# A change to a kernel

A Trainium2 kernel in Tile. Each change is traced through the code before it is run; then its result is given, and at the end why.

## The inputs

From the reference program:

~~~python
D_MODEL = 2048
BATCH = 1
SEQ = 512
DEPTH = 2
EPS = 1e-6
GRID_W = 64
HEAD_DIM = 128
ATTN_HEADS = D_MODEL // 256
KV_HEADS = max(1, ATTN_HEADS // 4)
ATTN_WIDTH = ATTN_HEADS * HEAD_DIM
KV_WIDTH = KV_HEADS * HEAD_DIM
Q_BLOCK = 128
ROPE_THETA = 10000.0
ROPE_HALF = HEAD_DIM // 2
LRU_WIDTH = D_MODEL // 2
LRU_BLOCKS = 8
LRU_BLOCK = LRU_WIDTH // LRU_BLOCKS
LRU_C = 8.0
CONV_W = 4
CONV_PAD = (2, 1)
EVEN_IN = ATTN_WIDTH + 2 * KV_WIDTH + ATTN_WIDTH + 2 * LRU_WIDTH
EVEN_MIX = ATTN_WIDTH + LRU_WIDTH
MLSTM_HEADS = 8
MLSTM_V_DIM = D_MODEL // MLSTM_HEADS
MLSTM_QK_DIM = MLSTM_V_DIM // 2
MLSTM_WIDTH = MLSTM_HEADS * MLSTM_V_DIM
MLSTM_QK_WIDTH = MLSTM_HEADS * MLSTM_QK_DIM
MLSTM_CHUNK = 128
N_GATE_SETS = 4
ODD_IN = 2 * MLSTM_QK_WIDTH + 3 * MLSTM_WIDTH + N_GATE_SETS * MLSTM_HEADS
N_EVEN = (DEPTH + 1) // 2
N_ODD = DEPTH // 2
kernel_name = 'hybrid_gqa_rglru_mlstm_encoder'
~~~

The reference program's inputs, by name, type and shape:

~~~text
x: float32 [1, 512, 2048]
norm_gain: float32 [2, 2048]
final_gain: float32 [2048]
even_w_in: float32 [1, 2048, 4608]
even_w_out: float32 [1, 2048, 2048]
q_norm_gain: float32 [1, 128]
k_norm_gain: float32 [1, 128]
conv_w: float32 [1, 4, 1024]
conv_b: float32 [1, 1024]
lru_wa: float32 [1, 2, 8, 128, 128]
lru_ba: float32 [1, 2, 1024]
lru_wx: float32 [1, 2, 8, 128, 128]
lru_bx: float32 [1, 2, 1024]
lru_lambda: float32 [1, 2, 1024]
odd_w_in: float32 [1, 2048, 8224]
odd_gate_bias: float32 [1, 4, 8]
odd_norm_gain: float32 [1, 2048]
odd_w_out: float32 [1, 2048, 2048]
~~~

## The kernel

This version passes the check below. Parts that the changes do not touch are left out, as marked.

~~~python
from collections import deque
from contextlib import ExitStack
import numpy as np
import concourse.bacc as bacc
import concourse.bass as bass
import concourse.tile as tile
from concourse import mybir
from concourse.bass_utils import run_bass_kernel_spmd
F32 = mybir.dt.float32
F32R = mybir.dt.float32r
I32 = mybir.dt.int32
AF = mybir.ActivationFunctionType
ALU = mybir.AluOpType
AX = mybir.AxisListType
P = 128
S = 512
D = 2048
NT = S // P
KT = D // P
NCH = KT // 2
EPS = 1e-6
# ... lines 22 to 27 stand in the diff
PB_GF = 136
PB_COLS = 152
class Builder:
    def __init__(self, ctx, tc, a):
        self.tc, self.nc, self.a = tc, tc.nc, a
# ... lines 33 to 35 left out
        self.wp = ent(tc.tile_pool(name="wts", bufs=3))
        self.wq = ent(tc.tile_pool(name="wops", bufs=4))
        self.sp = ent(tc.tile_pool(name="slots", bufs=NSLOT))
        self.hp = ent(tc.tile_pool(name="halves", bufs=8))
        self.mp = ent(tc.tile_pool(name="small", bufs=4))
        self.bank = ent(tc.tile_pool(name="bulk", bufs=4, space=mem.PSUM))
        self.aux = ent(tc.tile_pool(name="aux", bufs=4, space=mem.PSUM))
        self.dp = ent(tc.tile_pool(name="dram", bufs=1, space=mem.DRAM))
        self.lanes = [deque(), deque()]
        self.later = deque()
        self.ts = None
        self.held = False
        self.uid = 0
    def name(self, s):
        self.uid += 1
        return f"{s}{self.uid}"
    def slot(self, s, dt=F32):
        return self.sp.tile([P, SLOT], dt, tag="slot", name=self.name(s))
    def slot2(self, s, dt=F32):
        return self.slot(s, dt)[:, 0:1024].rearrange("p (a b) -> p a b", a=2)
    def half(self, s, dt=F32):
        return self.hp.tile([P, 512], dt, tag="half", name=self.name(s))
    def psum(self, s, dt=F32):
        return self.aux.tile([P, 512], dt, tag="aux", name=self.name(s))
    def small(self, n, s, bufs=4):
# ... lines 61 to 63 left out
    def add(self, lane, gen):
        self.lanes[lane].append(gen)
    def pump(self, lane, n=1):
        q = self.lanes[lane]
        while n > 0 and q:
# ... lines 69 to 73 left out
    def drain_until(self, lane, cond):
        while not cond():
            assert self.lanes[lane], "nothing left to wait for"
            self.pump(lane)
# ... lines 78 to 104 left out
    def log1p_exp_neg_abs(self, x, n):
# ... lines 106 to 109 left out
        nc.scalar.activation(e, ab, AF.Exp, scale=-1.0)
# ... lines 111 to 120 left out
    def split(self, h, l, x):
        self.nc.scalar.copy(h, x)
        self.nc.vector.tensor_sub(l, x, h.bitcast(F32))
# ... lines 124 to 127 left out
    def tr_split(self, oh, ol, xh, xl, view=None):
        for src, dst, eng in ((xh, oh, self.nc.scalar.copy), (xl, ol, self.nc.vector.tensor_copy)):
# ... lines 130 to 135 left out
    def mm3(self, out, ah, al, bh, bl, start=True, stop=True):
        self.mm(out, ah, bh, start=start, stop=False)
        self.mm(out, ah, bl, start=False, stop=False)
        self.mm(out, al, bh, start=False, stop=stop)
    def load_consts(self):
# ... lines 141 to 147 left out
        ps = self.psum("warm")
        for _ in range(12):
            self.mm(ps[:, 0:P], self.ones, self.ones, start=True, stop=True)
        self.rcol = self.const([P, NT], "rcol")
        self.rB = self.const([P, S], "rB")
        self.r2 = self.const([P, NT], "r2")
# ... lines 154 to 170 left out
    def emit_load(self, i):
        if i >= len(self.steps) or i in self.raw:
            return
        g, c = self.steps[i]
        if g.get("ld"):
            g["ld"](c)
        raw = self.wp.tile([P, 2, 512], F32, tag="raw", name=self.name("raw"))
        if g["lay"] in ("W7", "last"):
            r4 = raw.rearrange("p a (j f) -> p (a j) f", j=2)
            k = 2 * g["order"][c]
            self.nc.sync.dma_start(out=r4, in_=g["w"][k * P:(k + 4) * P, :].rearrange("(j p) f -> p j f", p=P))
            if g["lay"] == "last":
                self.raw[i], self.raw[i + 1] = r4, None
                return
            s = self.w7_sums(r4)
            for j in range(2):
                self.raw[i + j] = r4[:, 2 * j:2 * j + 2, :], s[:, j]
            return
        if i == 0:
            for j in range(2):
                self.nc.sync.dma_start(out=self.xraw[0][:, j, :], in_=self.a["xT"][j * P:(j + 1) * P, :])
# ... lines 192 to 198 stand in the diff
        g, c = self.steps[i]
        if i == 0:
            self.first_split(g)
            return
        if g.get("pre"):
            g["pre"](c)
# ... lines 205 to 210 stand in the diff
        wh = self.wq.tile([P, 2, 512], F32R, tag="wh", name=self.name("wh"))
        wl = self.wq.tile([P, 2, 512], F32R, tag="wl", name=self.name("wl"))
        if g["lay"] == "last":
            wh, wl = (t.rearrange("p a (j f) -> p (a j) f", j=2) for t in (wh, wl))
        self.split(wh, wl, raw)
        self.wsp[i] = (wh, wl)
    def first_split(self, g):
        raw = self.raw.pop(0)
        wh = self.wq.tile([P, 2, 512], F32R, tag="wh", name=self.name("wh"))
        wl = self.wq.tile([P, 2, 512], F32R, tag="wl", name=self.name("wl"))
        for part in g["first"]():
            self.split(wh[:, part, :], wl[:, part, :], raw[:, part, :])
        self.wsp[0] = (wh, wl)
    def bulk_mm(self, g, ps, xs, ws, b, c):
        (xh, xl), (wh, wl) = xs, ws
        f = slice(b * P, (b + 1) * P)
        for j in range(2):
            st = c == 0 and j == 0
            sp = c == NCH - 1 and j == 1
            if g["lay"] == "T":
                self.mm3(ps.rearrange("p (t s) -> p t s", t=2), wh[:, j, f], wl[:, j, f], xh[:, j], xl[:, j], st, sp)
            else:
                t, h = b // 2, slice(b % 2 * P, b % 2 * P + P)
                self.mm3(ps, xh[:, j, t, h], xl[:, j, t, h], wh[:, j, :], wl[:, j, :], st, sp)
    def ahead(self, i, loads, splits):
# ... lines 236 to 242 stand in the diff
        self.steps = [(g, c) for g in groups for c in range(NCH)]
        self.raw, self.wsp = {}, {}
        self.nload = self.nsplit = 0
        self.ahead(0, 2, 1)
        i = 0
# ... lines 248 to 253 stand in the diff
            while self.later:
                self.evac_later()
            if g["lay"] == "last":
                self.run_last(g, i)
                i += NCH
                continue
            for c in range(NCH):
                self.ahead(i, 3, 2)
                g["c"] = c
                ws = self.wsp.pop(i)
                for b in range(4):
                    if c == 0:
                        g["ps"][b] = self.bank.tile([P, 512], F32, tag="bulk", name=self.name("bk"))
                    self.bulk_mm(g, g["ps"][b], g["x"](c), ws, b, c)
                    if c < NCH - 1 and (b == 1 or b == 3 and g.get("busy")):
                        self.pump(0)
                if c == NCH - 1:
                    for b in range(4):
                        g["evac"](b, g["ps"][b])
                    if g.get("after"):
                        g["after"]()
                    self.pump(0)
                self.pump(1)
# ... lines 277 to 286 stand in the diff
            po.tensor_tensor(out=s[:, :, q, :], in0=x, in1=y, op=op)
        return s
    def w7_ops(self, raw, s):
        wh = self.wq.tile([P, 8, P], F32R, tag="wh", name=self.name("wh"))
        wl = self.wq.tile([P, 8, P], F32R, tag="wl", name=self.name("wl"))
# ... lines 292 to 297 stand in the diff
        ts = self.slot("ts")[:, 0:1024].rearrange("p (q s) -> p q s", q=4)
        po.tensor_tensor(out=ts[:, 0, :], in0=x[:, 1, 0, :], in1=x[:, 0, 0, :], op=ALU.subtract)
        po.tensor_tensor(out=ts[:, 2, :], in0=x[:, 1, 1, :], in1=x[:, 1, 0, :], op=ALU.subtract)
        po.tensor_tensor(out=ts[:, 1, :], in0=x[:, 1, 1, :], in1=ts[:, 0, :], op=ALU.subtract)
        po.tensor_tensor(out=ts[:, 3, :], in0=x[:, 0, 1, :], in1=ts[:, 1, :], op=ALU.subtract)
        bh, bl = self.ops7("b")
        self.split(*(b.rearrange("p (t j) s -> p t j s", t=2) for b in (bh, bl)), x)
        ops = {"B": (bh, bl)}
        self.ts_split()
        self.ts = ops, ts
        if not later:
            self.ts_split()
        return ops
    def ts_split(self):
        if self.ts:
            (ops, ts), self.ts = self.ts, None
            ops["T"] = self.ops7("t")
            self.split(*ops["T"], ts)
    def ops7(self, n):
        return [self.slot(n + w, F32R)[:, 0:1024].rearrange("p (q s) -> p q s", q=4) for w in "hl"]
    def cols7(self, ps, b, hf):
        p4 = ps.rearrange("p (q s) -> p q s", q=4)
        return p4[:, 0:2, :] if b == 3 else p4[:, 1:3, :] if hf else p4[:, 0:4:3, :]
    def run_w7(self, g, i):
        beside = g["f"] % 2 == 0
        pool, tag = (self.bank, "bulk") if beside else (self.aux, "aux")
        if not beside:
            self.drain_until(0, lambda: not self.held)
        ps = [None] * 4
        def product(n, c):
            a, kind, q, b, hf = self.W7[n]
            wh, wl = self.wsp[i + c]
            xh, xl = g["x"](c)[kind]
            out = self.cols7(ps[b], b, hf)
            xh, xl = (t[:, q, :].rearrange("p (q s) -> p q s", q=2) for t in (xh, xl))
            last = c == NCH - 1 and (b == 3 or hf == 1)
            self.mm3(out, wh[:, a, :], wl[:, a, :], xh, xl, c == 0 and hf == 0, last)
        for c in range(NCH):
            self.ahead(i + c, 4, 3)
            if c == 0:
                ps = [pool.tile([P, 512], F32, tag=tag, name=self.name("s7")) for _ in range(4)]
            for n in range(7):
                product(n, c)
            if c == NCH - 1:
                self.later.extend((g, b, ps[b]) for b in ((0, 1, 3, 2) if g.get("plain") else (1, 2, 3, 0)))
            self.wsp.pop(i + c)
            if c < NCH - 1:
                self.evac_later()
            if beside and c % 3 == 1:
# ... lines 347 to 352 stand in the diff
            (self.w7_plain if g.get("plain") else self.w7_evac)(g, b, ps)
    def w7_plain(self, g, b, ps):
        v = self.nc.vector
# ... lines 356 to 375 stand in the diff
        x = self.xres[g["f"]].rearrange("p f (t h s) -> p (f t) h s", t=2, h=2)
        p0, p1 = self.cols7(ps, b, 0), self.cols7(ps, b, 1)
        if b == 0:
            u = self.half("w7u")
            self.nc.scalar.copy(u, ps)
            u0, u1 = self.cols7(u, 0, 0), self.cols7(u, 0, 1)
            po.tensor_tensor(out=x[:, 0], in0=x[:, 0], in1=u0, op=ALU.add)
            v.tensor_add(u1, u0, u1)
            po.tensor_tensor(out=x[:, 1:4], in0=x[:, 1:4], in1=u1.unsqueeze(1).to_broadcast([P, 3, 2, P]),
                             op=ALU.add)
            g["evac"]()
        elif b == 1:
            v.tensor_add(x[:, 2:4], x[:, 2:4], p1.unsqueeze(1).to_broadcast([P, 2, 2, P]))
            v.tensor_add(x[:, 0], x[:, 0], p0)
        elif b == 2:
            v.tensor_add(x[:, 1:4:2], x[:, 1:4:2], p1.unsqueeze(1).to_broadcast([P, 2, 2, P]))
            v.tensor_add(x[:, 1], x[:, 1], p0)
        else:
            v.tensor_add(x[:, 2], x[:, 2], p0)
class Layer1(Builder):
    def x_load(self, src):
        def f(c):
            t = self.slot2("xr")
# ... lines 399 to 405 left out
    def x_split(self, c, lst, goff):
        for _ in self.x_parts(c, lst, goff):
            pass
    def x_parts(self, c, lst, goff):
        nc = self.nc
        raw = self.xraw.pop(c)
        h, l = self.slot2("xh", F32R), self.slot2("xl", F32R)
        for j in range(2):
            k = 2 * c + j
            gcol = self.pb[:, goff + k:goff + k + 1]
            nc.scalar.activation(h[:, j, :], raw[:, j, :], AF.Copy, scale=gcol)
            nc.vector.scalar_tensor_tensor(out=l[:, j, :], in0=raw[:, j, :], scalar=gcol,
                                           in1=h[:, j, :].bitcast(F32), op0=ALU.mult, op1=ALU.subtract)
            yield j
        lst.append(tuple(t.rearrange("p j (t s) -> p j t s", t=2) for t in (h, l)))
        for j in range(2):
            self.square_acc(raw[:, j, :], raw[:, j, :], c == 0 and j == 0)
    def x7_split(self, c, lst, goff):
        raw = self.xraw.pop(c)
        xg = self.slot2("xg")
# ... lines 426 to 429 left out
        lst.append(self.x7_ops(xg, c < NCH - 1))
# ... lines 431 to 439 left out
    def row_rsqrt(self, dst, tiles, more=None):
# ... lines 441 to 443 left out
        for i, tt in enumerate(tiles):
# ... lines 445 to 450 left out
    def stats_gen(self):
# ... lines 452 to 454 left out
        yield
        self.rope_tables()
        yield
        self.lam_prep()
        yield
    def row_bcast(self, col, n):
        scr = self.dp.tile([NT, P], F32, tag=n, name=n)
        self.nc.sync.dma_start(out=scr.rearrange("t p -> p t"), in_=col)
        self.nc.sync.dma_start(out=self.rB.rearrange("p (t q) -> p t q", t=NT), in_=scr.partition_broadcast(P))
    def stats2(self):
        v = self.nc.vector
        ms = self.row_rsqrt(self.r2, range(NT))
        v.tensor_mul(self.ms2, ms, self.r2)
        v.tensor_scalar(out=self.r2s, in0=self.r2, scalar1=SCALE, scalar2=None, op0=ALU.mult)
        self.row_bcast(self.r2, "rscr2")
# ... lines 470 to 529 left out
        for tt in range(NT):
# ... lines 531 to 537 left out
        for tt in range(NT):
# ... lines 539 to 568 left out
        for tt in range(NT + 2):
# ... lines 570 to 674 left out
    def lru_gen(self, i):
# ... lines 676 to 678 left out
        hl, wh, wl = [None] * 2, [None] * 2, [None] * 2
        rr, ii = [None] * 2, [None] * 2
        def conv(j):
# ... lines 682 to 684 left out
            nc.scalar.activation(xc[:, j, :], xp[:, j, 0:512], AF.Identity,
                                 bias=pb[:, PB_CB + b:PB_CB + b + 1],
                                 scale=pb[:, PB_CW + 4 * b:PB_CW + 4 * b + 1])
# ... lines 688 to 754 left out
    def mix_split(self, c):
        for ln in (0, 1):
            if c not in self.mixed:
                self.drain_until(ln, lambda: c in self.mixed or not self.lanes[ln])
# ... lines 759 to 770 left out
    def out1_evac(self, f):
        def evac():
            self.nc.sync.dma_start(
                out=self.x2d[2 * f * P:(2 * f + 2) * P, :].rearrange("(j p) s -> p j s", p=P),
                in_=self.xres.pop(f))
        return evac
class Layer2(Layer1):
    def gates_load(self):
        nc = self.nc
        raw = self.half("wgr").rearrange("p (k f) -> p k f", k=KT)
# ... lines 781 to 787 left out
    def gates_gen(self, g0):
        nc, v = self.nc, self.nc.vector
        self.held = True
        ps = self.psum("gt")
        out = ps.rearrange("p (t s) -> p t s", t=2)
        for c in range(NCH):
            while g0.get("c", -1) < c:
                yield
            xh, xl = g0["x"](c)
            for j in range(2):
                w = self.wg[c // 4][:, (2 * c + j) % 8, :]
                self.mm(out, w, xh[:, j], start=c + j == 0, stop=False)
                self.mm(out, w, xl[:, j], start=False, stop=c == NCH - 1 and j == 1)
            yield
        self.stats2()
        yield
        gt = self.half("gtT")
        nc.scalar.copy(gt[0:64], ps[0:64, :])
        self.held = False
        yield
        ps = self.psum("gt")
        for tt in range(NT):
            self.tr(ps[:, tt * 64:(tt + 1) * 64], gt[0:64, tt * P:(tt + 1) * P], self.ident[0:64, 0:64])
        raw = self.half("gtr")[:, 0:256].rearrange("p (t f) -> p t f", t=NT)
# ... lines 812 to 814 left out
        for tt in range(NT):
            v.scalar_tensor_tensor(out=g[:, tt, :], in0=g[:, tt, :], scalar=self.r2[:, tt:tt + 1],
# ... lines 817 to 828 left out
        yield
        rows = []
        for w in range(2):
# ... lines 832 to 834 left out
            rows.append(pt)
# ... lines 836 to 849 left out
        nc.scalar.activation(em, em, AF.Exp, scale=-1.0)
        v.tensor_scalar(out=F, in0=M, scalar1=-1.0, scalar2=None, op0=ALU.mult)
        self.negm = self.dp.tile([16, S], F32, tag="negm", name="negm")
        nc.sync.dma_start(out=self.negm[0:8, :], in_=F[0:8])
        nc.sync.dma_start(out=self.negm[8:16, :], in_=F[32:40])
        yield
        cols = []
        for w in range(2):
# ... lines 858 to 861 left out
            cols.append(pt)
        self.acol = self.const([P, NT, 40], "acol")
        self.ecol = self.const([P, NT, 40], "ecol")
        nc.scalar.copy(self.acol, cols[0][:, 0:256].rearrange("p (t f) -> p t f", t=NT)[:, :, 0:40])
        for tt in range(NT):
            v.tensor_scalar(out=self.ecol[:, tt, :], in0=cols[1][:, tt * 64:tt * 64 + 40],
                            scalar1=self.ms2[:, tt:tt + 1], scalar2=None, op0=ALU.mult)
        yield
    def qk_store(self, p, w, t):
        d = self.dp.tile([P, 2, S], F32, tag=f"qkd{p}{w}", name=f"qkd{p}{w}")
        self.nc.sync.dma_start(out=d, in_=t)
        self.qk[p, w] = d
    def qk_evac(self, p):
        def f(b, ps):
            if b % 2 == 0:
                self.qkt = self.slot2("qkt")
# ... lines 878 to 880 left out
        return f
    def z7_evac(self, f):
        def evac(t):
            for j in range(2):
                self.nc.gpsimd.tensor_tensor(out=t[:, j, :], in0=t[:, j, :], in1=self.rB, op=ALU.mult)
# ... lines 886 to 903 stand in the diff
            self.need_h(p)
            hb = self.hfb[p][tt // 2][:, tt % 2, :]
            s = self.half("sig")
            self.nc.scalar.activation(s, ps, AF.Sigmoid, scale=self.r2[:, tt:tt + 1])
            self.nc.vector.tensor_mul(hb, hb, s)
        return f
    def h_norm(self, p):
        nc = self.nc
        ssq, r = self.small(8, "ssqh", 2), self.small(8, "rh", 2)
        hfb, parts = self.hfb.pop(p), []
        for tt in range(NT):
            for h in range(2):
                s = self.half("hsq")[:, 0:256]
                nc.scalar.activation(s, hfb[tt // 2][:, tt % 2, h * 256:(h + 1) * 256], AF.Square,
                                     accum_out=ssq[:, 2 * tt + h:2 * tt + h + 1])
            if tt % 2:
                yield parts
        self.mean_rsqrt(r, ssq, 256, 8)
        for t in hfb:
            hh, hl = self.slot2("hh", F32R), self.slot2("hl", F32R)
            for i in range(2):
                for h in range(2):
                    c = 4 * len(parts) + 2 * i + h
                    o, l, x = (y[:, i, h * 256:(h + 1) * 256] for y in (hh, hl, t))
                    nc.scalar.activation(o, x, AF.Copy, scale=r[:, c:c + 1])
                    nc.vector.scalar_tensor_tensor(out=l, in0=x, scalar=r[:, c:c + 1], in1=o.bitcast(F32),
                                                   op0=ALU.mult, op1=ALU.subtract)
            parts.append((hh, hl))
            yield parts
# ... lines 933 to 938 stand in the diff
        nc.scalar.activation(z, z, AF.Silu)
# ... lines 940 to 945 stand in the diff
            t = self.slot2("hT")
            if p < 3:
                z = [self.half("zt") for _ in range(2)]
                for j in range(2):
                    nc.sync.dma_start(out=z[j], in_=self.zTd[(2 * c + j) * P:(2 * c + j + 1) * P, :])
            for j in range(2):
                k = 2 * c + j
                f = slice((k - 4 * p) * P, (k - 4 * p + 1) * P)
                ps = [self.psum("hT", F32R) for _ in range(2)]
                for w in range(2):
                    for tt in range(NT):
                        self.tr(ps[w][:, tt * P:(tt + 1) * P], hs[tt // 2][w][:, tt % 2, f], self.identr)
                gn = self.pb[:, PB_GN + k:PB_GN + k + 1]
                nc.scalar.activation(t[:, j, :], ps[0].bitcast(F32), AF.Copy, scale=gn)
                nc.vector.scalar_tensor_tensor(out=t[:, j, :], in0=ps[1].bitcast(F32), scalar=gn, in1=t[:, j, :],
                                               op0=ALU.mult, op1=ALU.add)
                if p < 3:
                    nc.gpsimd.tensor_tensor(out=t[:, j, :], in0=t[:, j, :], in1=z[j], op=ALU.mult)
                yield
            if p == 3:
                self.h3[c] = t
                continue
            nc.sync.dma_start(out=self.hTd[2 * c * P:(2 * c + 2) * P, :].rearrange("(j p) s -> p j s", p=P), in_=t)
            self.hT_stored.add(c)
    def need_h(self, p):
        if p not in self.h_done:
            self.drain_until(0, lambda: p in self.h_done)
    def head_gen(self, p, e):
        nc, v = self.nc, self.nc.vector
        h = 2 * p + e
        raw = self.slot2("qkr")
        for w in range(2):
            nc.sync.dma_start(out=raw[:, w, :], in_=self.qk[p, w][:, e, :])
        nm, dg = self.slot2("nm"), self.slot2("dg")
# ... lines 980 to 984 left out
        yield
        q, k = self.slot2("q2", F32R), self.slot2("k2", F32R)
        for w, t in enumerate((q, k)):
            self.split(t[:, 0, :], t[:, 1, :], raw[:, w, :])
        wA = [self.slot("wA", F32R) for _ in range(2)]
        wB = [self.slot("wB", F32R) for _ in range(2)]
        wC = self.slot("wC", F32R)
# ... lines 992 to 995 left out
        for j in range(NT):
            lo, hi = j * P, (j + 1) * P
            ps = self.psum("ST")
            js = slice(lo, hi)
            self.mm3(ps, k[:, 0, js], k[:, 1, js], q[:, 0, :], q[:, 1, :])
            dd = self.slot("dd")
            nf, nb = 512 - lo, hi
# ... lines 1003 to 1008 left out
            if lo:
                nc.scalar.activation(dd[:, nf:nf + lo], nm[:, 1, 0:lo], AF.Exp, bias=ab)
            rs = self.r2s[:, j:j + 1]
            v.scalar_tensor_tensor(out=dd[:, 0:nf], in0=ps[:, lo:512], scalar=rs, in1=dd[:, 0:nf],
# ... lines 1013 to 1015 left out
            self.split(wf[j][0], wf[j][1], dd[:, 0:nf])
            self.split(wb[j][0], wb[j][1], dd[:, nf:nf + nb])
            yield
        if e == 0:
            self.hfb[p] = [self.slot2("hfb") for _ in range(2)]
        for i in range(NT):
            pf, pk = self.psum("nf"), self.psum("nb")
            for j in range(i + 1):
                vv = self.v2[p, j]
                c = slice((i - j) * P, (i - j + 1) * P)
                self.mm3(pf[:, 0:258], wf[j][0][:, c], wf[j][1][:, c], vv[:, 0, e, :], vv[:, 1, e, :],
                         j == 0, j == i)
            for j in range(i, NT):
                vv = self.v2[p, j]
                c = slice(i * P, (i + 1) * P)
                self.mm3(pk[:, 0:258], wb[j][0][:, c], wb[j][1][:, c], vv[:, 0, e, :], vv[:, 1, e, :],
# ... lines 1032 to 1035 left out
                v.scalar_tensor_tensor(out=st[:, d:d + 1], in0=ps[:, 256:257], scalar=st[:, d:d + 1],
                                       in1=self.ecol[:, i, 32 * d + h:32 * d + h + 1], op0=ALU.max, op1=ALU.max)
            v.reciprocal(st[:, 2:4], st[:, 0:2])
            hb = self.hfb[p][i // 2][:, i % 2, e * 256:(e + 1) * 256]
            nc.scalar.activation(hb, pf[:, 0:256], AF.Copy, scale=st[:, 2:3])
            v.scalar_tensor_tensor(out=hb, in0=pk[:, 0:256], scalar=st[:, 3:4], in1=hb, op0=ALU.mult, op1=ALU.add)
# ... lines 1042 to 1047 stand in the diff
        if c >= 6:
            self.hs.append(self.x7_ops(self.h3.pop(c), c < NCH - 1))
            return
        for ln in (0, 1):
            if c not in self.hT_stored:
                self.drain_until(ln, lambda: c in self.hT_stored or not self.lanes[ln])
        raw = self.slot2("hTr")
        self.nc.sync.dma_start(out=raw, in_=self.hTd[2 * c * P:(2 * c + 2) * P, :]
                               .rearrange("(j p) s -> p j s", p=P))
        self.hs.append(self.x7_ops(raw, True))
    def h_op(self, c, j, hf):
        return tuple(t[:, 2 * hf + j, :] for t in self.hs[c]["B"])
    def out2_evac(self, f):
        def evac():
            x = self.xres[f]
            for j in range(2):
                k = 2 * f + j
                self.out2_square(k, slice(0, S))
                self.nc.scalar.activation(x[:, j, :], x[:, j, :], AF.Copy,
                                          scale=self.pb[:, PB_GF + k:PB_GF + k + 1])
            self.nc.sync.dma_start(out=self.x3d[2 * f * P:(2 * f + 2) * P, :].rearrange("(j p) s -> p j s", p=P),
                                   in_=self.xres.pop(f))
        return evac
# ... lines 1071 to 1083 left out
    def run_last(self, g, i0):
        nc, v = self.nc, self.nc.vector
        for c in range(NCH):
            self.ahead(i0 + c, 1, 0)
        gf = self.slot("gfrow")[:, 0:256]
        nc.sync.dma_start(out=gf, in_=self.a["gf_row"].partition_broadcast(P))
        for i in range(7):
            self.xres[i] = self.slot2("xres")
            nc.sync.dma_start(out=self.xres[i], in_=self.x3d[2 * i * P:(2 * i + 2) * P, :]
                                .rearrange("(j p) s -> p j s", p=P))
        def rows():
            ps = [self.psum("bk") for _ in range(2)]
            for k in range(KT):
                wh, wl = self.wsp[i0 + k // 4 * 2]
                xh, xl = self.h_op(k // 2, k % 2, 0)
                for b in range(2):
                    f = slice(b * P, (b + 1) * P)
                    self.mm3(ps[b][:, 0:256], wh[:, k % 4, f], wl[:, k % 4, f], xh, xl, k == 0, k == KT - 1)
# ... lines 1102 to 1104 left out
        def rows_norm(sq):
            r = self.small(2, "r3", 2)
            self.row_rsqrt(r, (0, 1), sq)
            yield
            rb = spread(r, 2)
            for n, i in enumerate((0, 1, 2, 7, 3, 4, 5, 6)):
# ... lines 1111 to 1116 left out
                else:
                    scale(n, i, slice(0, 256), rb)
            yield
# ... lines 1120 to 1133 left out
        def scale(n, i, cs, rb):
# ... lines 1135 to 1138 left out
        def columns(u, between):
            ps = self.psum("bk")[:, 0:256]
            ts = slice(u * P, (u + 1) * P)
            for k in range(KT):
                if k in (1, 7):
                    next(between)
                wh, wl = self.wsp[i0 + k // 4 * 2]
                xh, xl = self.h_op(k // 2, k % 2, 1)
                self.mm3(ps, xh[:, ts], xl[:, ts], wh[:, k % 4, :], wl[:, k % 4, :], k == 0, k == KT - 1)
# ... lines 1148 to 1158 left out
        def columns_norm(u, ps, s):
            t = self.slot("x3c")[:, 0:256]
# ... lines 1161 to 1164 left out
            yield
            rb = spread(r, 1)
            cs = slice(256 + u * P, 256 + (u + 1) * P)
            for i in range(7):
                scale(i, i, cs, rb)
# ... lines 1170 to 1172 left out
            yield
# ... lines 1174 to 1177 left out
        for _ in columns_norm(1, columns(1, step), s):
            pass
    def build(self):
        a = self.a
        self.qraw, self.qT, self.xpad, self.gate, self.mixv, self.mixd = {}, {}, {}, {}, {}, {}
        self.gate_done, self.value_done, self.mixed = set(), set(), set()
        self.xres, self.xraw, self.x1s, self.x2s, self.ms, self.hs = {}, {}, [], [], [], []
        self.qk, self.v2, self.hfb = {}, {}, {}
        self.h_done, self.hT_stored = set(), set()
        self.rq = [self.const([P, 16], f"rq{g}") for g in range(2)]
# ... lines 1188 to 1194 stand in the diff
        def grp(w, lo, lay, x, evac, **kw):
            return dict(w=w[:, lo:lo + 512], lay=lay, x=x, evac=evac, **kw)
        def kv_pre(c):
            self.x_split(c, self.x1s, PB_G1)
            if c == 3:
                self.more_consts()
            if c == NCH - 1:
                add(0, self.stats_gen())
        def qk_pre(c):
            if c == 0:
                self.gates_load()
                add(0, self.gates_gen(QK0))
            self.x7_split(c, self.x2s, PB_G2)
        def x2(c):
            return tuple(t.rearrange("p (t j) s -> p j t s", t=2) for t in self.x2s[c]["B"])
        x1 = self.x1s.__getitem__
        mx, hx = self.ms.__getitem__, self.hs.__getitem__
        add = self.add
        groups = [grp(w1, 1024, "tok", x1, self.kv_evac, pre=kv_pre, ld=self.x_load(a["xT"]),
                      first=lambda: self.x_parts(0, self.x1s, PB_G1),
                      after=lambda: add(0, self.k_gen()))]
# ... lines 1216 to 1225 left out
        L = [grp(w1, 2560 + 512 * g, "T", x1, self.xlru_evac(g), after=after_lru(g)) for g in range(2)]
        Q = [grp(w1, 512 * g, "tok", x1, self.q_evac(g), after=after_q(g)) for g in range(2)]
        GA = [grp(w1, 1536 + 512 * g, "T", x1, self.gate_evac(2 * g)) for g in range(2)]
        GL = [grp(w1, 3584 + 512 * g, "T", x1, self.gate_evac(4 + 2 * g)) for g in range(2)]
        groups += [Q[0], L[0], L[1], Q[1], GL[0], GL[1], GA[0], GA[1]]
        order = [0, 1, 4, 5, 6, 7, 2, 3]
        built = iter(order)
# ... lines 1233 to 1240 left out
        groups[-1]["pre"] = early
        groups += [dict(w=wo1[:, 256 * f:256 * f + 256], lay="W7", f=f, order=order, x=mx, evac=self.out1_evac(f),
                        pre=self.res_pre(f, a["xT"], None if f else late)) for f in range(8)]
        QK0 = grp(w2, 0, "T", x2, self.qk_evac(0), wqk=(0, 1024), pre=qk_pre, ld=self.x_load(self.x2d))
        def s7(lo, n, evac):
            return dict(w=w2[:, lo:lo + 256], lay="W7", f=n, order=range(NCH), x=self.x2s.__getitem__, plain=True,
                        evac=evac)
        def after_v(p):
            def f():
                add(0, self.head_gen(p, 0))
                add(0, self.head_gen(p, 1))
            return f
        SQ = [s7(1024 * w + 256 * p, 2 * (p - 1) + w, lambda t, p=p, w=w: self.qk_store(p, w, t))
              for p in range(1, 4) for w in range(2)]
        SZ = [s7(6144 + 256 * f, 6 + f, self.z7_evac(f)) for f in range(6)]
        Z3 = grp(w2, 6144 + 1536, "T", x2, self.z_evac, busy=True)
        V = [grp(w2, 2048 + 512 * p, "tok", x2, self.v_evac(p), after=after_v(p)) for p in range(4)]
        O = [grp(w2, 4096 + 512 * p, "tok", x2, self.o_evac(p), after=lambda p=p: add(1, self.hT_gen(p)))
# ... lines 1259 to 1265 stand in the diff
        def early2(c):
            if c >= 2:
                h_next()
        def late2(c):
            if c >= 6:
                h_next()
        groups[-1]["pre"] = early2
        groups += [dict(w=wo2[:, 256 * f:256 * f + 256], lay="W7", f=f, order=range(NCH), x=hx,
                        evac=self.out2_evac(f), pre=self.res_pre(f, self.x2d, None if f else late2))
                   for f in range(7)]
        groups.append(dict(w=wo2[:, 1792:2048], lay="last", order=range(NCH), pre=self.res_pre(7, self.x2d)))
        self.run_steps(groups)
    def w_chunk(self, g, c):
        if "wqk" in g:
            lo = g["wqk"]
            w = self.a["odd_w_in"][2 * c * P:(2 * c + 2) * P, :]
            return [w[:, l:l + 256].rearrange("(j p) f -> p j f", p=P) for l in lo]
        return super().w_chunk(g, c)
    def emit_load(self, i):
        if i < len(self.steps) and "wqk" in self.steps[i][0]:
            g, c = self.steps[i]
            if g.get("ld"):
                g["ld"](c)
            raw = self.wp.tile([P, 2, 512], F32, tag="raw", name=self.name("raw"))
# ... lines 1290 to 1296 left out
def _build(arrays):
    nc = bacc.Bacc("TRN2", target_bir_lowering=False, num_devices=1,
                   dynamic_dma_scratch_size=1024)
    a = {n: nc.dram_tensor(f"in_{n}_dram", arrays[n].shape, F32, kind="ExternalInput").ap() for n in _INS}
    a["out"] = nc.dram_tensor("out_dram", (D, S), F32, kind="ExternalOutput").ap()
    a["outc"] = nc.dram_tensor("outc_dram", (256, 256), F32, kind="ExternalOutput").ap()
# ... lines 1303 to 1307 left out
def _rope_tables():
    t = np.arange(S)
# ... lines 1310 to 1318 left out
def kernel(**inputs):
    i = {k: np.asarray(v) for k, v in inputs.items()}
    x = i["x"][0]
    def cols(v):
        return v.reshape(-1, P).T
    def cols2(v):
        return v.reshape(2, 8, P).transpose(2, 1, 0).reshape(P, 16)
    params = np.concatenate(
        [cols2(i["lru_ba"][0]), cols2(i["lru_bx"][0]), cols2(i["lru_lambda"][0]),
         i["conv_w"][0].reshape(4, 8, P).transpose(2, 1, 0).reshape(P, 32), cols(i["conv_b"][0]),
         cols(i["norm_gain"][0]), cols(i["norm_gain"][1]), cols(i["odd_norm_gain"][0]),
         cols(i["final_gain"])], axis=1)
# ... lines 1331 to 1336 left out
    arrays = {
        "xT": np.ascontiguousarray(x.T),
# ... lines 1339 to 1354 left out
    out = np.ascontiguousarray(res.results[0]["out_dram"].T)
    out[256:, D - 256:] = res.results[0]["outc_dram"]
    return out.reshape(1, S, D)
~~~

## The check

Each version is built for the chip and then run in the instruction-level simulator with its race detector on. The run must end, and the outputs must be finite and agree with the reference within bounds. A version can fail by a data race, a semaphore race, a deadlock, NaN or inf, wrong values, a read of memory that it has not written, or a refusal by the build. The simulator fills memory that was never written with NaN and refuses most reads of bytes that still belong to an earlier tile. Tile gives a tile its slot at its first write; tiles of one tag take their slots in the order in which the code first writes them, while other ready work may be reordered; a deadlock over slots is found when the kernel is built.

## Change 1, to the kernel above

~~~diff
--- before.py
+++ after.py
@@ -22,6 +22,8 @@
 SCALE = 128 ** -0.5
 NEG = -1e30
 SLOT = 1032
+O7, V7 = (0, 1), ()
+STD = 'V0 V1 V2 V3 O2 O3'
 NSLOT = 37
 PB_BA, PB_BX, PB_LAM, PB_CW, PB_CB = 0, 16, 32, 48, 80
 PB_G1, PB_G2, PB_GN = 88, 104, 120
@@ -192,7 +194,7 @@
                 self.nc.sync.dma_start(out=raw[:, j, :], in_=self.w_chunk(g, c)[:, j, :])
         else:
             self.nc.sync.dma_start(out=raw, in_=self.w_chunk(g, c))
-        self.raw[i] = raw
+        self.raw[i] = (raw, self.w7_sums(raw, 1)) if g["lay"] == "W7c" else raw
     def emit_split(self, i):
         if i >= len(self.steps):
             return
@@ -205,6 +207,9 @@
         raw = self.raw.pop(i)
         if g["lay"] == "W7":
             self.wsp[i] = self.w7_ops(*raw)
+            return
+        if g["lay"] == "W7c":
+            self.wsp[i] = self.w7c_ops(*raw)
             return
         if raw is None:
             return
@@ -236,7 +241,9 @@
         while self.nload <= i + loads:
             self.emit_load(self.nload)
             self.nload += 1
-        while self.nsplit <= i + splits:
+        def room():
+            return sum(2 if g["lay"] == "W7c" else 1 for g, _ in self.steps[i:self.nsplit + 1]) <= 4
+        while self.nsplit <= i + splits and room():
             self.emit_split(self.nsplit)
             self.nsplit += 1
     def run_steps(self, groups):
@@ -248,6 +255,10 @@
         for g in groups:
             if g["lay"] == "W7":
                 self.run_w7(g, i)
+                i += NCH
+                continue
+            if g["lay"] == "W7c":
+                self.run_w7c(g, i)
                 i += NCH
                 continue
             g["ps"] = [None] * 4
@@ -277,10 +288,10 @@
                 i += 1
     W7 = ((0, "B", 0, 0, 0), (5, "T", 1, 0, 1), (2, "B", 1, 1, 0), (6, "T", 2, 1, 1),
           (7, "B", 3, 2, 0), (4, "T", 0, 2, 1), (3, "T", 3, 3, 0))
-    def w7_sums(self, raw):
+    def w7_sums(self, raw, n=2):
         po = self.nc.gpsimd
-        s = self.slot("w7s")[:, 0:1024].rearrange("p (c q f) -> p c q f", c=2, q=4)
-        r = raw.rearrange("p (c j) (h f) -> p c j h f", c=2, h=2)
+        s = self.slot("w7s")[:, 0:1024].rearrange("p (c q f) -> p c q f", c=n, q=4)
+        r = raw.rearrange("p (c j) (h f) -> p c j h f", c=n, h=2)
         a11, a21, a12, a22 = (r[:, :, j, h, :] for j in range(2) for h in range(2))
         for q, x, y, op in ((0, a21, a22, ALU.add), (2, a11, a21, ALU.subtract),
                             (1, s[:, :, 0, :], a11, ALU.subtract), (3, a12, s[:, :, 1, :], ALU.subtract)):
@@ -292,6 +303,13 @@
         self.split(wh[:, 0:4, :], wl[:, 0:4, :], raw.rearrange("p j (h f) -> p (j h) f", h=2))
         self.split(wh[:, 4:8, :], wl[:, 4:8, :], s)
         return wh, wl
+    def w7c_ops(self, raw, s):
+        ops = []
+        for x in (raw.rearrange("p j (h f) -> p (j h) f", h=2), s[:, 0]):
+            h, l = (self.wq.tile([P, 4, 256], F32R, tag=t, name=self.name(t)) for t in ("wh", "wl"))
+            self.split(h, l, x)
+            ops.append((h, l))
+        return ops
     def x7_ops(self, raw, later=False):
         po = self.nc.gpsimd
         x = raw.rearrange("p j (t s) -> p t j s", t=2)
@@ -347,6 +365,32 @@
                 self.pump(0)
         if g.get("after"):
             g["after"]()
+    def run_w7c(self, g, i):
+        self.drain_until(0, lambda: not self.held)
+        ps = [None] * 2
+        def products(u, c):
+            for a, kind, q, b, hf in self.W7:
+                wh, wl = (t[:, a % 4, :].rearrange("p (q s) -> p q s", q=2) for t in self.wsp[i + c][a // 4])
+                xh, xl = (t[:, q, u * P:(u + 1) * P] for t in g["x"](c)[kind])
+                last = c == NCH - 1 and (b == 3 or hf == 1)
+                self.mm3(self.cols7(ps[u][b], b, hf), xh, xl, wh, wl, c == 0 and hf == 0, last)
+        for c in range(NCH):
+            self.ahead(i + c, 2, 1)
+            for u in range(2):
+                if c == 0:
+                    while u and self.later:
+                        self.evac_later()
+                    pool, tag = ((self.bank, "bulk"), (self.aux, "aux"))[u]
+                    ps[u] = [pool.tile([P, 512], F32, tag=tag, name=self.name("s7")) for _ in range(4)]
+                products(u, c)
+                if c == NCH - 1:
+                    part = dict(plain=True, cols=True, evac=lambda x, u=u: g["evac"](u, x))
+                    self.later.extend((part, b, ps[u][b]) for b in (0, 1, 3, 2))
+                    while u == 0 and self.later:
+                        self.evac_later()
+            self.wsp.pop(i + c)
+        if g.get("after"):
+            g["after"]()
     def evac_later(self):
         if self.later:
             g, b, ps = self.later.popleft()
@@ -356,20 +400,22 @@
         p0, p1 = self.cols7(ps, b, 0), self.cols7(ps, b, 1)
         if b == 0:
             g["out"], g["u"] = self.slot2("x7"), self.half("w7u")
-        x = g["out"].rearrange("p f (t h s) -> p (f t) h s", t=2, h=2)
+        x = g["out"].rearrange("p t (f h s) -> p f t h s" if g.get("cols") else "p f (t h s) -> p f t h s",
+                               h=2, s=P)
+        x11, x12, x21, x22 = (x[:, f, t] for f in range(2) for t in range(2))
         u0, u1 = self.cols7(g["u"], 0, 0), self.cols7(g["u"], 0, 1)
         if b == 0:
             self.nc.scalar.copy(g["u"], ps)
             v.tensor_add(u1, u0, u1)
         elif b == 1:
-            v.tensor_add(x[:, 0], u0, p0)
-            v.tensor_add(x[:, 3], u1, p1)
+            v.tensor_add(x11, u0, p0)
+            v.tensor_add(x22, u1, p1)
         elif b == 3:
-            v.tensor_add(x[:, 2], x[:, 3], p0)
+            v.tensor_add(x21, x22, p0)
         else:
-            v.tensor_add(x[:, 1], u1, p1)
-            v.tensor_add(x[:, 3], x[:, 3], p1)
-            v.tensor_add(x[:, 1], x[:, 1], p0)
+            v.tensor_add(x12, u1, p1)
+            v.tensor_add(x22, x22, p1)
+            v.tensor_add(x12, x12, p0)
             g["evac"](g.pop("out"))
     def w7_evac(self, g, b, ps):
         v, po = self.nc.vector, self.nc.gpsimd
@@ -886,18 +932,45 @@
             self.nc.scalar.activation(t, t, AF.Silu)
             self.nc.sync.dma_start(out=self.zTd[2 * f * P:(2 * f + 2) * P, :].rearrange("(j p) s -> p j s", p=P), in_=t)
         return evac
+    def o7_evac(self, p):
+        def evac(u, x):
+            for t in range(2):
+                self.nc.scalar.activation(x[:, t, :], x[:, t, :], AF.Sigmoid, scale=self.r2[:, 2 * t + u:2 * t + u + 1])
+            d = self.dp.tile([P, 2, S], F32, tag=f"og{p}{u}", name=f"og{p}{u}")
+            self.nc.sync.dma_start(out=d, in_=x)
+            self.og[p, u] = d
+        return evac
+    def v7_evac(self, p):
+        def evac(u, x):
+            for t in range(2):
+                self.nc.scalar.activation(x[:, t, :], x[:, t, :], AF.Copy, scale=self.r2[:, 2 * t + u:2 * t + u + 1])
+            d = self.dp.tile([P, 2, S], F32, tag=f"vd{p}{u}", name=f"vd{p}{u}")
+            self.nc.sync.dma_start(out=d, in_=x)
+            self.vd[p, u] = d
+        return evac
+    def v_gen(self, p):
+        nc = self.nc
+        for u in range(2):
+            x = self.slot2("vr")
+            nc.sync.dma_start(out=x, in_=self.vd[p, u])
+            for th in range(2):
+                t = self.v_tile(p, 2 * th + u)
+                self.split(t[:, 0, :, 0:256], t[:, 1, :, 0:256], x[:, th, :].rearrange("p (h d) -> p h d", h=2))
+        yield
+    def v_tile(self, p, tt):
+        t = self.v2[p, tt] = self.slot("vv", F32R).rearrange("p (w h d) -> p w h d", w=2, h=2)
+        self.nc.gpsimd.memset(t[:, 0, :, 256:258].bitcast(F32), 1.0)
+        self.nc.gpsimd.memset(t[:, 1, :, 256:258].bitcast(F32), 0.0)
+        return t
     def v_evac(self, p):
         def f(tt, ps):
             nc = self.nc
-            t = self.slot("vv", F32R).rearrange("p (w h d) -> p w h d", w=2, h=2)
+            t = self.v_tile(p, tt)
             r = self.r2[:, tt:tt + 1]
             v2 = ps.rearrange("p (h d) -> p h d", h=2)
             nc.scalar.activation(t[:, 0, :, 0:256], v2, AF.Copy, scale=r)
             nc.vector.scalar_tensor_tensor(out=t[:, 1, :, 0:256], in0=v2, scalar=r,
                                            in1=t[:, 0, :, 0:256].bitcast(F32), op0=ALU.mult, op1=ALU.subtract)
-            nc.gpsimd.memset(t[:, 0, :, 256:258].bitcast(F32), 1.0)
-            nc.gpsimd.memset(t[:, 1, :, 256:258].bitcast(F32), 0.0)
-            self.v2[p, tt] = t
         return f
     def o_evac(self, p):
         def f(tt, ps):
@@ -933,6 +1006,7 @@
     def z_evac(self, b, ps):
         nc = self.nc
         c = 6 + b // 2
+        self.need_h(3)
         self.drain_until(1, lambda: c in self.h3)
         t, z = self.h3[c][:, b % 2, :], self.half("z3")
         nc.vector.tensor_mul(z, ps, self.rB)
@@ -940,6 +1014,14 @@
         nc.vector.tensor_mul(t, t, z)
     def hT_gen(self, p):
         nc = self.nc
+        if (p, 0) in self.og:
+            for u in range(2):
+                s = self.slot2("og")
+                nc.sync.dma_start(out=s, in_=self.og[p, u])
+                for t in range(2):
+                    hb = self.hfb[p][t][:, u, :]
+                    nc.gpsimd.tensor_tensor(out=hb, in0=hb, in1=s[:, t, :], op=ALU.mult)
+                yield
         for hs in self.h_norm(p):
             yield
         for c in (2 * p, 2 * p + 1):
@@ -1042,6 +1124,8 @@
             yield
         if e == 1:
             self.h_done.add(p)
+            if (p, 0) in self.og:
+                self.add(1, self.hT_gen(p))
             for j in range(NT):
                 self.v2.pop((p, j))
     def h_split(self, c):
@@ -1188,7 +1272,7 @@
         self.x2d = self.dp.tile([D, S], F32, tag="x2d", name="x2d")
         self.hTd = self.dp.tile([D, S], F32, tag="hTd", name="hTd")
         self.zTd = self.dp.tile([D, S], F32, tag="zTd", name="zTd")
-        self.h3 = {}
+        self.h3, self.og, self.vd = {}, {}, {}
         self.x3d = self.dp.tile([D, S], F32, tag="x3d", name="x3d")
         self.load_consts()
         w1, wo1, w2, wo2 = a["even_w_in"], a["even_w_out"], a["odd_w_in"], a["odd_w_out"]
@@ -1259,7 +1343,17 @@
              for p in range(4)]
         for g in V + O:
             g["busy"] = True
-        groups += [QK0] + SQ + SZ + [V[0], V[1], O[0], V[2], O[1], V[3], O[2], O[3], Z3]
+        def w7c(lo, evac):
+            return dict(w=w2[:, lo:lo + 512], lay="W7c", order=range(NCH), x=self.x2s.__getitem__, evac=evac)
+        SC = [w7c(2048 + 512 * p, self.v7_evac(p)) for p in V7] + [w7c(4096 + 512 * p, self.o7_evac(p)) for p in O7]
+        def reload():
+            for p in V7:
+                add(0, self.v_gen(p))
+                add(0, self.head_gen(p, 0))
+                add(0, self.head_gen(p, 1))
+        if SC:
+            SC[-1]["after"] = reload
+        groups += [QK0] + SQ + SZ + SC + [{"V": V, "O": O}[t[0]][int(t[1])] for t in STD.split()] + [Z3]
         h_built = iter(range(NCH))
         def h_next():
             self.h_split(next(h_built))
~~~

### Trace

1. The diff, hunk by hunk.
 - Constants `O7, V7, STD`. `NSLOT = 37` is unchanged.
 - `emit_load` and `emit_split` gain a "W7c" case: raw plus `w7_sums(raw, 1)`, then `w7c_ops`.
 - `ahead` gains `room()`, which limits the `wh`/`wl` tiles.
 - `run_steps` dispatches `run_w7c`. `w7_sums` takes `n`. `w7c_ops` makes two `wh` and two `wl` tiles.
 - `run_w7c` uses four "bulk" banks for u=0 and four "aux" banks for u=1.
 - `w7_plain` gets named blocks and a `cols` view.
 - `o7_evac`, `v7_evac`, `v_gen` and `v_tile` are new, and `v_evac` uses `v_tile`.
 - `z_evac` gains `need_h(3)`. `hT_gen` loads `og` slots and multiplies `hfb`. `head_gen` queues `hT_gen` itself when `og` exists.
 - The group order becomes QK0, SQ, SZ, two W7c groups (O0, O1), then V0 V1 V2 V3 O2 O3 Z3.

2. Does the W7c arithmetic match? With `n=1` the raw view is c=1, j=2, h=2, f=256, and `s[:, 0]` is [P,4,256]. `a // 4` picks raw or sums and `a % 4` the block, in the order `w7_ops` used. `xh` is [P,128] stationary, `wh` is [P,2,128] moving, and `cols7` gives [P,2,128]. The output rows are tokens 256t+128u, the columns 256 features of block f. The view "p t (f h s) -> p f t h s" then gives `x[:, f, t]`. The scale column `2*t+u` and `hfb[p][t][:, u, :]` name the same token tile. The algebra closes.

3. PSUM flags: start is given for c=0, hf=0, and in `W7` each b meets hf=0 before hf=1. The Trainium skill's PSUM page says that a matmul without `first_mm` overwrites where the bit is clear, so the hf=1 columns start cleanly after that clear.

4. Banks: SZ5 has f=11, so it sits in aux. The u=0 half takes bulk, which SZ4 left during SZ5. The u=1 half first runs `while u and self.later: self.evac_later()`, which empties aux. At c=7 the u=0 banks are evacuated immediately, and u=1's at the next group, before its aux or lane use. Nothing is pumped inside `run_w7c`. No cycle here.

5. `wh`/`wl` have 4 buffers. At SZ5 c=6 the live steps are 6, 7 and W0: 1+1+2=4. W1 waits until W7c c=0, where W0 and W1 make 4. In W7c two steps always make 4. `raw` has 3 buffers: at SZ5 c=7 W1, W2, W3 are live, and W0 has been split at c=6. Both counts fit.

6. "slot" during W7c: `x2s` holds 8 chunks of B and T, two tiles each, so 32. At SZ5 c=7 W1..W3 have a `w7s` each: 35. When the `x7` is written, W1 has been split, so 32+2+1=35. This fits 37.

7. "slot" during the V groups. T is last read by the W7c groups, while B is read through Z3, so 16 slots remain taken. Each V adds four "vv" tiles, freed when both heads of that p are finished. Before the change, O0 stood between V1 and V2, giving lane 0 time. Does the new order still hold 37?

8. Lane 0 pumps: for a busy group, two per c for c=0..6 and one at the end: 15. A head yields once, four times over j, and four times over i: 9, plus the finish. The pump body is left out; take first that the finish uses a pump, so 10 per head. V1: pumps 1–15. V2: 16–30. V3: 31–45. Head (0,0) takes 1–10, (0,1) 11–20, (1,0) 21–30, (1,1) 31–40.

9. Therefore p=0 finishes at pump 20, V2 c=2, b=1, and `self.add(1, self.hT_gen(p))` enters lane 1. One lane 1 pump per c: c2 and c3 do the `og` tiles, c4 and c5 the squares, c6 and c7 write the two `hh`/`hl` pairs. At V3 c0 the first "hT" tile is written, c1 finishes its second half, and its store is emitted only at the call ending c2. The four `hh`/`hl` tiles stay live until the second chunk's transposes, at c3.

10. V2's evacuation, after pump 29, writes the four vv of p=2, while p=1's four are still needed by head (1,1). Then head (1,1) runs: pump 31 sets up; 32 is j=0; 33, 34 and 35 are j=1, 2, 3. Pump 35 is V3 c=2, b=1.

11. Live "slot" tiles at pump 35: B 16; vv of p=1 and p=2, 8; `hfb[1]`, 2; `hh`/`hl` of p=0, 4; "hT", 1. The head holds `q2` and `k2`, 2; `nm`, 1, read by the Exp at j=3; `wA`, `wB`, `wC`, 5; `dd`, 1. The w tiles total 5×1032=5160 columns, and the weights need 2×2×1280=5120, so all five are in use by j=3. The total is 40 even without `dg`. The pool has 37.

12. Does it depend on the unseen pump rule? If a finish costs no pump, head (1,1) reaches j=3 at pump 32, V3 c=0 b=3. `hT_gen(0)` entered at V2 c1, so its four splits and "hT" are live, and V2's vv came after pump 29. The total is again 40.

13. Does the same count contradict the passing version? There at V2 c=2 the head (1,1) is at j=3, vv are only p=1's 4, and `hT_gen(0)` has one pair plus one `hfb` half: 16+4+2+3+9=34, 35 with `dg`. This fits, so the counting method agrees with the passing code.

14. Can the scheduler slip out? First writes of one tag keep code order. The last w or `dd` tile of head (1,1) needs a slot whose release lies with code later than itself: B with Z3, vv with head (1,1)'s own products and later heads, the `hh` tiles with transposes whose evacuation follows a later-written "hT" tile. The waiting write blocks those very readers, so nothing frees a slot.

15. Remaining places: `need_h(3)` in `z_evac` drains before `h3` is sought; `og` in DRAM is written before its loads; `v_gen` is unused as `V7` is empty. The `og` multiply on GpSimd touches SBUF only.

16. Forecast: the arithmetic and banks hold, but the V0–V3 run keeps a second vv set beside `hT_gen(0)` and a full head. Demand of about 40 slots against 37 should leave a circular wait, found at the build. The uncertainty lies in the omitted head lines.

Verdict before the run: it deadlocks (chance of passing: 14 in 100).

### Result

The version deadlocked.

~~~text
DeadlockException: Deadlock detected!
Tile wB1851_12684 (needed by I-12801, InstTensorTensor from kernel.py::125) is waiting for a slot of tag 'slot' of pool 'slots' (bufs=37); all of that tag's slots are held by bh1048_6574, bh1057_6621, bh1067_6671, bh1083_6765, bh1093_6822, bh1103_6879, bh1113_6936, bh1123_6995, bl1049_6575, bl1058_6622, bl1068_6672, bl1084_6766, bl1094_6823, bl1104_6880, bl1114_6937, bl1124_6996, dd1867_12791, dg1837_12628, hfb1805_12444, hfb1806_12445, hh1841_12647, hh1857_12727, hl1842_12648, hl1858_12728, nm1836_12627, vv1756_12140, vv1757_12145, vv1758_12150, vv1759_12155, vv1862_12767, vv1863_12772, vv186 [cut]
Tile nb1883_12869 (needed by I-12873, InstMatmult from kernel.py::127) is waiting for a slot of tag 'aux' of pool 'aux' (bufs=4); all of that tag's slots are held by ST1878_12840, hT1871_12807, hT1872_12808, nf1882_12868.
Tile bk1983_13488 (needed by I-13489, InstMatmult from kernel.py::127) is waiting for a slot of tag 'bulk' of pool 'bulk' (bufs=4); all of that tag's slots are held by bk1876_12826, bk1877_12833, bk1880_12854, bk1881_12861.
Tile wh2013_13645 (needed by I-13647, InstTensorCopy from kernel.py::124) is waiting for a slot of tag 'wh' of pool 'wops' (bufs=4); all of that tag's slots are held by wh1953_13313, wh1966_13401, wh1981_13484, wh2001_13568.
Tile raw2037_13835 (needed by I-13836, InstDMACopy from kernel.py::196) is waiting for a slot of tag 'raw' of pool 'wts' (bufs=3); all of that tag's slots are held by raw2000_13566, raw2012_13643, raw2023_13736.
If the tiles on a line above must be live at the same time, raise bufs= for their tag or give some of them another tag.
  line 1447, in kernel: nc = _build(arrays)
  line 1397, in _build: with tile.TileContext(nc) as tc:
~~~

## Trying a fix

Step 11 found this: `wB1851` lacks one of 37 slots. The list, cut at `vv186`, shows 16 `bh`/`bl`, four `hh`/`hl` and `vv1756`–`vv1759` beside `vv1862` onwards. V2's evacuation must therefore follow the emission of p=1's heads and p=0's transposes; likewise V3's.

~~~diff
--- before.py
+++ after.py
@@ -966,4 +966,7 @@
         def f(tt, ps):
             nc = self.nc
+            if p > 1:
+                self.drain_until(1, lambda: 2 * p - 3 in self.hT_stored)
+                self.need_h(p - 1)
             t = self.v_tile(p, tt)
             r = self.r2[:, tt:tt + 1]
~~~

Before V2 and V3 write `vv`, lane 1 finishes the older `hT_gen` and lane 0 the preceding heads. Only one `vv` set then meets a full head. The tightest point found is V3 c=5 at j=2: 16 B, 4 `vv`, 2 `hfb`, 4 `hh`/`hl` and 10 for the head, 36 of 37. The left-out pump and head lines, and the values, which the deadlock hid, remain the risk. Chance of passing: 82 in 100.

The patched version passed the check.

The pass confirms that the patched order fits 37 slots and that the values agree; it was not run on a chip. The try's "36 of 37" is not the tightest point: p=1's first "hT" tile has its turn at the end of V3 c=5, so by the same count j=3 at c=6 wants 37, if `dg` is still held there, which rests on left-out lines. The patch cures the fault with, by count, more order than needed: in the cause, "must" is too strong, since by count `need_h` alone peaks at 37, though that was not run alone. It emits the rest of those heads and transposes before the next group's products instead of between them.

## Why change 1 failed

The deciding rule is the check's: tiles of one tag are first written in code order, so a waiting first write cannot be rescued by a release that itself depends on that write or on a later first write of the tag. The change broke a distance rather than a wait: before it, O0 stood between V1 and V2, and its 15 pumps let both heads of p=1 finish before V2's evacuation. No line enforced that.

On a chip. The build stops while the instructions are being ordered, so no program exists and nothing reaches a chip.

The trace in hindsight. Step 14 and the two `vv` sets of step 10 decided it; the cause is right, the timing is not.

- Step 8: "V1: pumps 1–15" omits V0's closing pump, after `after()`. The order of the names fits V1 2–16, V2 17–31 and 9 pumps per head; "10 per head" was a guess at the left-out body.
- Step 9: "finishes at pump 20" should be 19, V2 c=1; the `hh` pairs come at c5 and c6, and the first "hT" tile's turn is V2 c7, not V3 c0.
- Step 10: "after pump 29" should be 30; "pump 31" for head (1,1)'s setup should be 28, before V2's evacuation, and the turns of j=0 to j=3 are pumps 29 to 32.
- Step 11: "The total is 40 even without `dg`" counts j=3. The build stops at j=2, where 38 are wanted with `dg` counted. No "hT" slot is among the holders printed, and `q2` and `k2` are absent too: ST1878, the j=3 score, already has its aux bank.
- Step 12: its case, a finish that costs no pump, is the one that fits, but "V3 c=0 b=3" should be b=1 and "after pump 29" should be 30.
- Step 13: "at V2 c=2" should be c=0. There `hT_gen(0)` has written no pair yet and both `hfb` halves of p=0 are live, so the count is 33, or 34 with `dg`, which still fits.

The result settles that the missing head lines did not rescue it.

To carry over. When a change reorders groups that feed generators through one shared tag, count the new group's tiles beside those the unfinished generator still needs, and, where the sum exceeds the pool, look for a line that forces that generator to finish first.
